# A change to a kernel

A Trainium2 kernel in Tile. Each change is traced through the code before it is run; then its result is given, and at the end why.

## The inputs

From the reference program:

~~~python
D_MODEL = 1024
BATCH = 1
SEQ = 128
DEPTH = 2
DEC_BATCH = 1
DEC_SEQ = 512
PAST_LEN = 128
N_GROUPS = 4
GROUP_W = D_MODEL // N_GROUPS
HEAD_DIM = 64
CONV_CH = GROUP_W
CONV_WIDTH = 3
SGU_W = GROUP_W
SGU_HEADS = SGU_W // HEAD_DIM
CHUNK = 128
MLA_HEADS = 4
MLA_NOPE = 64
MLA_ROPE = 32
MLA_V = GROUP_W // MLA_HEADS
MLA_Q_LORA = D_MODEL // 4
MLA_KV_LORA = D_MODEL // 8
SWA_HEADS = GROUP_W // HEAD_DIM
SWA_KV_HEADS = 2
SWA_GROUP = SWA_HEADS // SWA_KV_HEADS
SWA_WINDOW = 128
SWA_BLOCK = 128
Q_BLOCK = 128
MLP_HIDDEN = 4 * D_MODEL
GRID_W = 64
ROPE_THETA = 10000.0
EPS = 1e-6
N_MOD = 6
IN_COLS = 3 * CONV_CH + 2 * SGU_W + MLA_Q_LORA + MLA_KV_LORA + MLA_ROPE + (SWA_HEADS + 2 * SWA_KV_HEADS) * HEAD_DIM
MLA_SCALE = (MLA_NOPE + MLA_ROPE) ** -0.5
SWA_SCALE = HEAD_DIM ** -0.5
NEG_INF = -1e30
kernel_name = 'hybrid_flow_prefix_step'
~~~

The reference program's inputs, by name, type and shape:

~~~text
x_prompt: float32 [1, 128, 1024]
x_sample: float32 [1, 512, 1024]
cache_mla_ckv: float32 [1, 2, 128, 128]
cache_mla_kpe: float32 [1, 2, 128, 32]
cache_swa_k: float32 [1, 2, 128, 2, 64]
cache_swa_v: float32 [1, 2, 128, 2, 64]
c: float32 [1, 1024]
c_ctx: float32 [1024]
w_ada: float32 [2, 1024, 6144]
b_ada: float32 [2, 6144]
norm1: float32 [2, 1024]
norm2: float32 [2, 1024]
w_in: float32 [2, 1024, 2208]
conv_w: float32 [2, 3, 256]
sgu_norm: float32 [2, 256]
sgu_w: float32 [2, 4, 128, 128]
sgu_b: float32 [2, 4, 128]
mla_q_norm: float32 [2, 256]
mla_w_q_up: float32 [2, 256, 384]
mla_kv_norm: float32 [2, 128]
mla_w_kv_up: float32 [2, 128, 512]
swa_sink: float32 [2, 4]
w_out: float32 [2, 1024, 1024]
mlp_w1: float32 [2, 1024, 4096]
mlp_w2: float32 [2, 4096, 1024]
final_norm: float32 [1024]
~~~

## The kernel

This version passes the check below. Parts that the changes do not touch are left out, as marked.

~~~python
from contextlib import ExitStack
import numpy as np
import concourse.bass as bass
import concourse.tile as tile
from concourse import mybir
from concourse._compat import with_exitstack
from concourse.masks import make_identity
F32 = mybir.dt.float32
F32R = mybir.dt.float32r
BF16 = mybir.dt.bfloat16
AF = mybir.ActivationFunctionType
ALU = mybir.AluOpType
AX = mybir.AxisListType
PSUM = bass.MemoryType.PSUM
D = 1024
KT = 8
LAT = 512
CTX = 128
TOK = LAT + CTX
DEPTH = 2
HID = 4096
EPS = 1e-6
MLA_SCALE = 96 ** -0.5
SWA_SCALE = 0.125
GELU_C = 0.044715
ADA_PLAN = ((4, 4, 4), 1, (0,) * 8, (1,1,1,0,0,0,0,0))
K_FIRST = (0, 1, 2, 3, 4, 5, 6, 7)
NORM_AT = (3, 4, 5, 6)
CB_AT = 2
NB = 4
POOLED = (0, 1, 2, 3)
C1 = ((1, 1), )
C2 = ((1, 1, 0), (1, 0, 0))
SIDE = ()
ORDER2 = ("sgu", "up", "ckv", "cq", "kpe", "k", "q", "v")
GELU_S = float(np.sqrt(2.0 / np.pi))
HALVES = ((0, 384), (384, 256))
REGIONS = (((0, 384, 0),), ((384, 128, 0), (512, 128, 1)))
U_SQ, U_SK, U_AC, U_AX, U_AB = 0, 2, 3, 5, 7
U_W1 = 9
U_W2 = 41
N_UNITS = 73
V_BADA, V_N1, V_N2, V_QN, V_CW, V_SB, V_END = 0, 48, 56, 64, 66, 72, 76
R_KV, R_SG, R_SINK, R_END = 0, 128, 384, 388
@with_exitstack
def step_kernel(ctx, tc, xT, wf, wt, wt3, wo1, wo2, wq, wkvs, wada, wnat, wnat2, vec, rows, fnorm, cvec, cache, kpec,
                masks, rope_s, rope_q, rope_k, o_y, o_ckv, o_kpe, o_k, o_v):
    nc = tc.nc
    const = ctx.enter_context(tc.tile_pool(name="const", bufs=1))
    lay = ctx.enter_context(tc.tile_pool(name="lay", bufs=1))
    pool_a = ctx.enter_context(tc.tile_pool(name="pa", bufs=12))
    pool_b = ctx.enter_context(tc.tile_pool(name="pb", bufs=6))
    pool_p = ctx.enter_context(tc.tile_pool(name="pp", bufs=5))
    pool_t = ctx.enter_context(tc.tile_pool(name="pt", bufs=3))
    rawp = ctx.enter_context(tc.tile_pool(name="raw", bufs=3))
    hlp = ctx.enter_context(tc.tile_pool(name="hl", bufs=4))
    t2 = ctx.enter_context(tc.tile_pool(name="t2", bufs=3))
    sm = ctx.enter_context(tc.tile_pool(name="sm", bufs=2))
    mm = ctx.enter_context(tc.tile_pool(name="mm", bufs=2, space=PSUM))
    fl = ctx.enter_context(tc.tile_pool(name="fl", bufs=2, space=PSUM))
    s2 = ctx.enter_context(tc.tile_pool(name="s2", bufs=2, space=PSUM))
    uid = [0]
    def nm(s):
        uid[0] += 1
        return f"{s}_{uid[0]}"
    turn = [0]
    def bank(s="bk", which=None):
        if which is None:
            which = turn[0]
            turn[0] ^= 1
        return (mm, fl)[which].tile([128, 512], F32, tag=("mm", "fl")[which], name=nm(s))
    def bank2(s="bk2"):
        return s2.tile([128, 2, 512], F32, tag="s2", name=nm(s))
    def ta(shape, s, dt=F32R):
        return pool_a.tile(shape, dt, tag="a", name=nm(s))
    def tb(shape, s, dt=F32R):
        return pool_b.tile(shape, dt, tag="b", name=nm(s))
    def tp(shape, s):
        return pool_p.tile(shape, F32, tag="p", name=nm(s))
    def tt(shape, s, dt=F32R):
        return pool_t.tile(shape, dt, tag="t", name=nm(s))
    def pair():
        return [ta([128, 2, TOK], "y") for _ in range(2)]
    def tmp2(shape, s):
        return t2.tile(shape, F32, tag="t2", name=nm(s))
    def f(ap):
        return ap.bitcast(F32)
    x = const.tile([128, KT, TOK], F32, name="x")
    cb = const.tile([128, 2, D], F32, name="cb")
    cs = const.tile([128, 2, KT], F32, name="cs")
    nc.sync.dma_start(out=cs, in_=cvec)
    vecs = []
    for l in range(DEPTH):
        vecs.append(const.tile([128, V_END], F32, name=f"vec{l}"))
    nc.sync.dma_start(out=vecs[0], in_=vec[0])
    for k in range(0, KT, 2):
        nc.scalar.dma_start(out=x[:, k:k + 2, :], in_=xT[:, k:k + 2, :])
    ident = const.tile([128, 128], F32, name="ident")
    make_identity(nc, ident)
    ones = const.tile([128, 1], F32, name="ones")
    nc.vector.memset(ones, 1.0)
    mhalf = const.tile([128, 8], F32, name="mhalf")
    nc.gpsimd.memset(mhalf, -0.5)
    fn = const.tile([128, KT], F32, name="fn")
    msk = const.tile([128, 768], BF16, name="msk")
    rq = const.tile([128, TOK], F32, name="rq")
    def late_consts():
        wide = tt([128, 768], "wide", F32)
        nc.sync.dma_start(out=wide, in_=masks)
        nc.vector.tensor_copy(msk, wide)
        nc.sync.dma_start(out=vecs[1], in_=vec[1])
        nc.sync.dma_start(out=rq, in_=rope_q)
        nc.sync.dma_start(out=fn, in_=fnorm)
    ce = const.tile([128, 2, KT], F32, name="ce")
    nc.scalar.activation(ce, cs, AF.Exp, scale=-1.0)
    nc.vector.tensor_scalar_add(ce, ce, 1.0)
    nc.vector.reciprocal(ce, ce)
    nc.vector.tensor_mul(cs, cs, ce)
    def broadcast_c():
        for g in range(2):
            for j in range(2):
                ps = bank("cb")
                for i in range(4):
                    k = 4 * j + i
                    nc.tensor.matmul(ps[:, 128 * i:128 * (i + 1)], lhsT=cs[:, g, k:k + 1].to_broadcast([128, 128]),
                                     rhs=ident, start=True, stop=True)
                nc.scalar.copy(cb[:, g, 512 * j:512 * (j + 1)], ps)
    modt = [const.tile([128, 2, 48], F32, name=f"mod{l}") for l in range(DEPTH)]
    mods = [[modt[l][:, g, :] for g in range(2)] for l in range(DEPTH)]
    gains = [[[const.tile([128, KT], F32, name=f"gain{l}{g}{n}") for n in range(2)] for g in range(2)]
             for l in range(DEPTH)]
    def ada_tile(l, ct, pool=None):
        raw = pool([128, D], "adaw", F32) if pool else rawp.tile([128, D], F32, tag="raw", name=nm("adaw"))
        nc.sync.dma_start(out=raw, in_=wada[l, ct])
        junk = bank2("junk").rearrange("p a b -> p (a b)")
        for g in range(2):
            nc.vector.tensor_tensor_reduce(
                out=raw if g else junk, in0=raw, in1=cb[:, g, :], op0=ALU.mult, op1=ALU.add, scale=1.0,
                scalar=vecs[l][:, V_BADA + ct:V_BADA + ct + 1], accum_out=mods[l][g][:, ct:ct + 1])
        v, k = divmod(ct, KT)
        if v in (1, 4):
            gain(l, v // 4, k, 1)
    def gain(l, n, k, w):
        base, c0 = (V_N1, V_N2)[n], (KT, 4 * KT)[n] + k
        for g in range(2):
            nc.vector.scalar_tensor_tensor(
                out=gains[l][g][n][:, k:k + w], in0=mods[l][g][:, c0:c0 + w], scalar=1.0,
                in1=vecs[l][:, base + k:base + k + w], op0=ALU.add, op1=ALU.mult)
    class AdaRows:
        def __init__(self, k0, nk):
            self.k0, self.nk = k0, nk
            self.ps = bank2("adar") if nk == 4 else bank("adar").rearrange("p (v n) -> p v n", v=2)
        def step(self, k, raw):
            w = 128 * self.nk
            for v in range(2):
                nc.tensor.matmul(self.ps[0:2, v, :], lhsT=cs[:, :, k], rhs=raw[:, w * v:w * v + w],
                                 start=(k == 0 and (v == 0 or self.nk == 4)),
                                 stop=(k == KT - 1 and (v == 1 or self.nk == 4)))
        def finish(self):
            k0, nk = self.k0, self.nk
            r = ta([128, 2, 128 * nk], "adas", F32)
            nc.scalar.copy(r[0:2], self.ps[0:2])
            pt = bank("adat")
            for v in range(2):
                for k in range(nk):
                    c0 = 2 * (nk * v + k)
                    nc.tensor.transpose(pt[:, c0:c0 + 2], r[0:2, v, 128 * k:128 * k + 128], ident[0:2, 0:2])
            for v in range(2):
                c0 = KT * v + k0
                nc.vector.tensor_tensor(
                    out=modt[0][:, :, c0:c0 + nk].rearrange("p g k -> p k g"),
                    in0=pt[:, 2 * nk * v:2 * nk * (v + 1)].rearrange("p (k g) -> p k g", g=2),
                    in1=vecs[0][:, V_BADA + c0:V_BADA + c0 + nk].unsqueeze(2).to_broadcast([128, nk, 2]), op=ALU.add)
            gain(0, 0, k0, nk)
    def ada_stream():
        for v in range(2, 6):
            for k in range(KT):
                yield 0, v * KT + k
        for ct in range(48):
            yield 1, ct
    ada_it = ada_stream()
    ada_block = [0]
    def ada_steps(n, pool=None):
        for _ in range(n):
            t = next(ada_it, None)
            if t is not None:
                ada_tile(*t, pool)
    def load_unit(src, n=1024, pool=False):
        raw = rawp.tile([128, 1024], F32, tag="raw", name=nm("raw"))
        nc.sync.dma_start(out=raw[:, :n], in_=src)
        hl = hlp.tile([128, 2, 1024], F32R, tag="hl", name=nm("hl"))
        nc.scalar.copy(hl[:, 0, :n], raw[:, :n])
        (nc.gpsimd if pool else nc.vector).tensor_sub(hl[:, 1, :n], raw[:, :n], f(hl[:, 0, :n]))
        return hl
    def transpose(out, src):
        nc.tensor.transpose(out, src, ident)
    def mm3(out, lhs, rhs, start, stop):
        nc.tensor.matmul(out, lhsT=lhs[0], rhs=rhs[0], start=start, stop=False)
        nc.tensor.matmul(out, lhsT=lhs[0], rhs=rhs[1], start=False, stop=False)
        nc.tensor.matmul(out, lhsT=lhs[1], rhs=rhs[0], start=False, stop=stop)
    def split(h_out, l_out, src):
        nc.scalar.copy(h_out, src)
        nc.vector.tensor_sub(l_out, src, f(h_out))
    class Norm:
        def __init__(self):
            self.rb = None
            self.s = tp([128, TOK], "ss")
        def add(self, k, t0, n, pool=False):
            if k == 0:
                nc.scalar.activation(self.s[:, t0:t0 + n], x[:, k, t0:t0 + n], AF.Square)
                return
            sq = tmp2([128, 384], "sq")
            nc.scalar.activation(sq[:, :n], x[:, k, t0:t0 + n], AF.Square)
            (nc.gpsimd if pool else nc.vector).tensor_add(self.s[:, t0:t0 + n], self.s[:, t0:t0 + n], sq[:, :n])
        def rstd(self, half):
            for rb in self.rstd_steps(half):
                pass
            return rb
        def rstd_steps(self, half):
            t0, n = HALVES[half]
            nt = n // 128
            two = bank2("rb")
            rb, ps = two[:, 0, :], two[:, 1, :]
            for i in range(nt):
                nc.tensor.matmul(ps[:, i:i + 1], lhsT=self.s[:, t0 + 128 * i:t0 + 128 * (i + 1)],
                                 rhs=ones, start=True, stop=True)
            st = sm.tile([128, 2, 4], F32, tag="nst", name=nm("nst"))
            nc.vector.tensor_scalar(out=st[:, 0, :nt], in0=ps[:, :nt], scalar1=1.0 / D, scalar2=EPS,
                                    op0=ALU.mult, op1=ALU.add)
            nc.gpsimd.tensor_tensor(out=st[:, 1, :nt], in0=st[:, 0, :nt], in1=mhalf[:, :nt], op=ALU.pow)
            yield rb
            for i in range(nt):
                nc.tensor.matmul(rb[:, 128 * i:128 * (i + 1)],
                                 lhsT=st[:, 1, i:i + 1].to_broadcast([128, 128]), rhs=ident,
                                 start=True, stop=True)
            yield rb
    def first_modulate():
        h = [ta([128, 2, TOK], "h") for _ in range(KT)]
        ar = AdaRows(0, 4)
        norm = Norm()
        for k in range(KT):
            for t0, n in HALVES:
                norm.add(k, t0, n)
        nrb = tp([128, TOK], "rbs")
        ts = [None] * KT
        for i in range(3):
            two = ta([128, 2, TOK], "xr", F32)
            ts[2 * i], ts[2 * i + 1] = two[:, 0, :], two[:, 1, :]
        ts[6], ts[7] = tp([128, TOK], "xr"), tp([128, TOK], "xr")
        def norm_steps():
            for half, (t0, n) in enumerate(HALVES):
                for rb in norm.rstd_steps(half):
                    yield
                nc.scalar.copy(nrb[:, t0:t0 + n], rb[:, :n])
            for k in range(KT):
                nc.vector.tensor_mul(ts[k], x[:, k, :], nrb)
            yield
        with tc.manual_schedule(engines={mybir.EngineType.PE}):
            steps = norm_steps()
            for k in range(KT):
                raw = (tb if k % 2 == 0 or k >= 6 else tt)([128, D], "adan", F32)
                nc.sync.dma_start(out=raw, in_=wnat[k])
                ar.step(k, raw)
                if k in NORM_AT:
                    next(steps)
            next(steps)
            ar.finish()
            ar = AdaRows(4, 2)
            for k in range(0, KT, 2):
                raw = tb([128, 2, 512], "adan", F32)
                nc.sync.dma_start(out=raw, in_=wnat2[:, k:k + 2, :])
                if k == CB_AT:
                    broadcast_c()
                for i in range(2):
                    ar.step(k + i, raw[:, i, :])
            ar.finish()
        for k in (6, 7):
            ada_tile(0, k, tb)
            ada_tile(0, KT + k, tb)
        for k in K_FIRST:
            t = ts[k]
            for t0, n, g in ((0, LAT, 0), (LAT, CTX, 1)):
                nc.scalar.activation(t[:, t0:t0 + n], t[:, t0:t0 + n], AF.Identity,
                                     scale=gains[0][g][0][:, k:k + 1], bias=mods[0][g][:, k:k + 1])
            nc.scalar.copy(h[k][:, 0, :], t)
            nc.vector.tensor_sub(h[k][:, 1, :], t, f(h[k][:, 0, :]))
        late_consts()
        return h
    class Modulate:
        def __init__(self, norm, l, which):
            self.norm, self.l, self.which, self.sh = norm, l, which, (0, 24)[which]
            self.h, self.rb = [None] * KT, [None] * 2
        def step(self, half, k):
            if half == 0:
                self.h[k] = ta([128, 2, TOK], "h")
            if k == 0:
                self.rb[half] = self.norm.rstd(half)
            b0 = HALVES[half][0]
            t = tmp2([128, 384], "mt")
            for t0, n, g in REGIONS[half]:
                o = t0 - b0
                nc.vector.scalar_tensor_tensor(
                    out=t[:, o:o + n], in0=x[:, k, t0:t0 + n], scalar=gains[self.l][g][self.which][:, k:k + 1],
                    in1=self.rb[half][:, o:o + n], op0=ALU.mult, op1=ALU.mult)
            for t0, n, g in REGIONS[half]:
                o = t0 - b0
                shift = mods[self.l][g][:, self.sh + k:self.sh + k + 1]
                hh = self.h[k][:, 0, t0:t0 + n]
                nc.scalar.activation(hh, t[:, o:o + n], AF.Identity, bias=shift)
                nc.vector.scalar_tensor_tensor(
                    out=self.h[k][:, 1, t0:t0 + n], in0=t[:, o:o + n], scalar=shift,
                    in1=f(hh), op0=ALU.add, op1=ALU.subtract)
    class Final:
        def __init__(self, norm):
            self.norm, self.rb, self.h = norm, [None] * 2, None
        def step(self, half, k):
            t0, n = HALVES[half]
            if k == 0:
                self.rb[half] = self.norm.rstd(half)
            if k % 2 == 0:
                self.y = ta([128, 2, 384], "yo", F32)
            nc.vector.scalar_tensor_tensor(out=self.y[:, k % 2, :n], in0=x[:, k, t0:t0 + n], scalar=fn[:, k:k + 1],
                                           in1=self.rb[half][:, :n], op0=ALU.mult, op1=ALU.mult)
            if k % 2:
                (nc.sync if k % 4 == 1 else nc.scalar).dma_start(out=o_y[:, k - 1:k + 1, t0:t0 + n],
                                                                 in_=self.y[:, :, :n])
    def act(h, k, t0, n):
        return h[k][:, 0, t0:t0 + n], h[k][:, 1, t0:t0 + n]
    def gate_add(ps, m, half, l, gate, norm):
        b0 = HALVES[half][0]
        for t0, n, g in REGIONS[half]:
            nc.vector.scalar_tensor_tensor(
                out=x[:, m, t0:t0 + n], in0=ps[:, t0 - b0:t0 - b0 + n],
                scalar=mods[l][g][:, gate + m:gate + m + 1], in1=x[:, m, t0:t0 + n],
                op0=ALU.mult, op1=ALU.add)
        if norm is not None:
            norm.add(m, *HALVES[half], m < 6)
    def layer(l, h, next_norm, nxt):
        vl = vecs[l]
        row = lay.tile([128, R_END], F32, tag="row", name=nm("row"))
        nc.sync.dma_start(out=row, in_=rows[l].partition_broadcast(128))
        nsink = lay.tile([128, 4], F32, tag="nsink", name=nm("nsink"))
        nc.vector.tensor_scalar_mul(nsink, row[:, R_SINK:R_SINK + 4], -1.0)
        sink = row[:, R_SINK:R_SINK + 4]
        def tm_block(srcs, kn, cols, evac):
            seq = (0, 1, 2, 3)
            us = {i: load_unit(srcs[i], kn * cols) for i in seq}
            ks = [i * kn + k for i in seq for k in range(kn)]
            if l == 0:
                ada_steps(ADA_PLAN[0][ada_block[0]], tt)
                ada_block[0] += 1
            for tiles in ((0, 1, 2), (3, 4)):
                if len(tiles) == 3:
                    pss = {t: bank("tm") for t in tiles}
                else:
                    two = bank2("tm")
                    pss = {t: two[:, i, :] for i, t in enumerate(tiles)}
                for i in seq:
                    u = us[i]
                    for t in tiles:
                        for k in range(kn):
                            kk = i * kn + k
                            mm3(pss[t][:, :cols], act(h, kk, 128 * t, 128),
                                (u[:, 0, k * cols:(k + 1) * cols], u[:, 1, k * cols:(k + 1) * cols]),
                                kk == ks[0], kk == ks[-1])
                for t in tiles:
                    evac(t, pss[t])
        st = lay.tile([128, 3, 8], F32, tag="st", name=nm("st"))
        rstd = lay.tile([128, 3, 8], F32, tag="rstd", name=nm("rstd"))
        def tm_rstd(kind, tiles, width, pre=1.0):
            a, b = tiles[0], tiles[-1] + 1
            nc.vector.tensor_scalar(out=st[:, kind, a:b], in0=st[:, kind, a:b], scalar1=pre / width,
                                    scalar2=EPS, op0=ALU.mult, op1=ALU.add)
            nc.gpsimd.tensor_tensor(out=rstd[:, kind, a:b], in0=st[:, kind, a:b], in1=mhalf[:, a:b], op=ALU.pow)
        def sumsq(kind, t, src):
            junk = tmp2([128, 256], "junk")
            nc.scalar.activation(junk[:, :src.shape[-1]], src, AF.Square, accum_out=st[:, kind, t:t + 1])
        cq = tb([128, 5, 256], "cq", F32)
        ckp = tb([128, 1280], "ckp", F32)
# ... lines 380 to 408 left out
        def gelu2(out, ps):
            a = tmp2([128, 256], "ga")
            nc.scalar.activation(a, ps, AF.Square)
            nc.vector.scalar_tensor_tensor(out=a, in0=a, scalar=1.0 / GELU_C, in1=ps, op0=ALU.add, op1=ALU.mult)
            nc.scalar.activation(a, a, AF.Tanh, scale=GELU_S * GELU_C)
            nc.vector.scalar_tensor_tensor(out=out, in0=a, scalar=1.0, in1=ps, op0=ALU.add, op1=ALU.mult)
        def evac_u(t, ps):
# ... lines 416 to 418 left out
            if t in (2, 4):
                tiles = (0, 1, 2) if t == 2 else (3, 4)
                tm_rstd(1, tiles, 128)
                for i in tiles:
                    nc.vector.scalar_tensor_tensor(
                        out=ckv[:, i, :], in0=ckv[:, i, :], scalar=rstd[:, 1, i:i + 1],
                        in1=row[:, R_KV:R_KV + 128], op0=ALU.mult, op1=ALU.mult)
            if t == 4:
                nc.sync.dma_start(out=o_ckv[l], in_=ckv[:, 4, :])
        kw = tb([128, 2, TOK], "kw")
        vw = tb([128, 5, 2, 2, 64], "vw")
        vctx = lay.tile([128, 128], F32, tag="vctx", name=nm("vctx"))
        slot_of = (0, 1, 3, 4)
        def evac_v(t, ps):
            sv = ps[:, 256:384].rearrange("p (n d) -> p n d", n=2)
            if t < 4:
                split(vw[:, slot_of[t], :, 0, :], vw[:, slot_of[t], :, 1, :], sv)
            else:
                nc.scalar.copy(vctx, ps[:, 256:384])
                nc.sync.dma_start(out=o_v[l], in_=vctx)
            gelu2(v_t[:, t, :], ps[:, :256])
            sumsq(2, t, v_t[:, t, :])
            if t in (2, 4):
                tiles = (0, 1, 2) if t == 2 else (3, 4)
                tm_rstd(2, tiles, 256, 0.25)
                a, b = tiles[0], tiles[-1] + 1
                nc.vector.tensor_scalar_mul(rstd[:, 2, a:b], rstd[:, 2, a:b], 0.5)
                for i in tiles:
                    nc.vector.scalar_tensor_tensor(
                        out=v_t[:, i, :], in0=v_t[:, i, :], scalar=rstd[:, 2, i:i + 1],
                        in1=row[:, R_SG:R_SG + 256], op0=ALU.mult, op1=ALU.mult)
                    split(vhl[0][:, i, :], vhl[1][:, i, :], v_t[:, i, :])
        tm_block([wt[l, 1, i] for i in range(4)], 2, 384, evac_v)
        tm_block([wt[l, 0, i] for i in range(4)], 2, 384, evac_u)
        tm_block([wt3[l, i] for i in range(4)], 2, 288, evac_q)
        ws = load_unit(wkvs[l, :, 512:1024], 512)
        wsH, wsL = (ws[:, s, 0:512].rearrange("p (h q) -> p h q", h=4) for s in range(2))
        for hd in range(4):
            ps = bank("sgu")
            d0 = 64 * hd
            mm3(ps[:, :320], (wsH[:, hd, :], wsL[:, hd, :]),
                (vhl[0][:, :, d0:d0 + 64], vhl[1][:, :, d0:d0 + 64]), True, True)
            nc.vector.scalar_tensor_tensor(
                out=u_t[:, :, d0:d0 + 64], in0=ps[:, :320].rearrange("p (t d) -> p t d", t=5),
                scalar=vl[:, V_SB + hd:V_SB + hd + 1], in1=u_t[:, :, d0:d0 + 64],
                op0=ALU.add, op1=ALU.mult)
        fillers = [wf[l, U_SK], wf[l, U_SQ], wf[l, U_SQ + 1]]
        fillers += [wf[l, un + c] for c in range(2) for un in (U_AC, U_AX, U_AB)] + [wo1[l, m] for m in range(8)]
        loaded = []
        def next_unit():
            while fillers and len(loaded) < 2:
                src = fillers.pop(0)
                loaded.append(load_unit(src, src.shape[-1]))
            return loaded.pop(0)
        def fm_tile():
            u = next_unit()
            out = []
            for t0, n in HALVES:
                ps = bank("fm", 1)
                for k in range(KT):
                    mm3(ps[:, :n], (u[:, 0, 128 * k:128 * (k + 1)], u[:, 1, 128 * k:128 * (k + 1)]),
                        act(h, k, t0, n), k == 0, k == KT - 1)
                out.append(ps)
                if t0 == 0:
                    yield
            if l == 0:
                ada_steps(ADA_PLAN[1])
            return out
        def run(gen):
            for _ in gen:
                pass
        rs = tt([128, 2, LAT], "rs", F32)
        nc.sync.dma_start(out=rs, in_=rope_s)
        cc = tp([128, 2, 128], "cc")
        nc.sync.dma_start(out=cc, in_=cache[l, :, 1:3, :])
        qw = [tb([128, 2, TOK], "qw") for _ in range(2)]
        xc = lay.tile([128, 3, 128], F32, tag="xc", name=nm("xc"))
        split(kw[:, 0, 256:384], kw[:, 1, 256:384], cc[:, 0, :])
        split(vw[:, 2, :, 0, :], vw[:, 2, :, 1, :], cc[:, 1, :].rearrange("p (n d) -> p n d", n=2))
        def qk(i):
            pss = yield from fm_tile()
            raw, tmp = tp([128, LAT], "fr"), tp([128, LAT], "ft")
            sc = -SWA_SCALE if i < 2 else 1.0
            nc.scalar.activation(raw[:, 0:384], pss[0][:, 0:384], AF.Copy, scale=sc)
            nc.scalar.activation(raw[:, 384:LAT], pss[1][:, 0:128], AF.Copy, scale=sc)
# ... lines 504 to 516 left out
        def sgu_fm():
            for c in range(2):
                for t0, n in HALVES:
                    ps = bank("sgut", 1)
                    for i in range(n // 128):
                        transpose(ps[:, 128 * i:128 * (i + 1)], u_t[:, t0 // 128 + i, 128 * c:128 * (c + 1)])
                    yield
                    nc.scalar.activation(y_sgu[c][:, 0, t0:t0 + n], ps[:, :n], AF.Copy, scale=0.5)
                    nc.vector.scalar_tensor_tensor(
                        out=y_sgu[c][:, 1, t0:t0 + n], in0=ps[:, :n], scalar=0.5,
                        in1=f(y_sgu[c][:, 0, t0:t0 + n]), op0=ALU.mult, op1=ALU.subtract)
        y_conv = pair()
        cbuf = [None] * 4
        def conv_c(c):
            pc = yield from fm_tile()
            t, y = tt([128, TOK], "ct", F32), tp([128, TOK], "cy")
            cbuf[2 * c], cbuf[2 * c + 1] = t, y
            for (t0, n), ps in zip(HALVES, pc):
                nc.scalar.copy(t[:, t0:t0 + n], ps[:, :n])
        def conv_x(c):
            t, y = cbuf[2 * c], cbuf[2 * c + 1]
            px = yield from fm_tile()
            for (t0, n), ps in zip(HALVES, px):
                nc.vector.tensor_mul(t[:, t0:t0 + n], t[:, t0:t0 + n], ps[:, :n])
            w = vl[:, V_CW + 3 * c:V_CW + 3 * c + 3]
            nc.scalar.activation(y, t, AF.Copy, scale=w[:, 1:2])
            for a, b in ((0, LAT), (LAT, TOK)):
                nc.vector.scalar_tensor_tensor(out=y[:, a + 1:b], in0=t[:, a:b - 1], scalar=w[:, 0:1],
                                               in1=y[:, a + 1:b], op0=ALU.mult, op1=ALU.add)
                nc.vector.scalar_tensor_tensor(out=y[:, a:b - 1], in0=t[:, a + 1:b], scalar=w[:, 2:3],
                                               in1=y[:, a:b - 1], op0=ALU.mult, op1=ALU.add)
        def conv_b(c):
            y = cbuf[2 * c + 1]
            pb = yield from fm_tile()
            for (t0, n), ps in zip(HALVES, pb):
                nc.vector.tensor_mul(y[:, t0:t0 + n], y[:, t0:t0 + n], ps[:, :n])
            split(y_conv[c][:, 0, :], y_conv[c][:, 1, :], y)
        y_swa = pair()
        RNG = ((0, 3), (0, 4), (1, 4), (2, 3))
        MSK = (384, 128, 128, 0)
        ORDER = ((0, 1, 2, 3), (2, 3, 4, 1))
        def finish(pv, dst, kt, r0, q0, n):
            yt = tmp2([128, 256], "yt")
            r = slice(r0, r0 + 64)
            nc.scalar.copy(yt[0:64, :n], pv[64:128, :n])
            nc.vector.tensor_add(yt[r, :n], pv[0:64, :n], yt[0:64, :n])
            split(dst[kt][r, 0, q0:q0 + n], dst[kt][r, 1, q0:q0 + n], yt[r, :n])
        PS, PTS = {}, {}
        def swa_front(i):
# ... lines 566 to 568 left out
            S = bank2("S")
            P = PS[i] = [tp([128, 512], "P") for _ in range(2)]
            a = sm.tile([128, 4, 2], F32, tag="as", name=nm("as"))
# ... lines 572 to 591 left out
        def swa_back(i):
            hq, hf = divmod(i, 2)
            n, g = divmod(hq, 2)
            P = PS.pop(i)
            PT = [tt([128, 2, 2, 256], "PT") for _ in range(2)]
# ... lines 597 to 619 left out
        def ctx_softmax(S, P, snk):
            a = sm.tile([128, 4, 4], F32, tag="ac", name=nm("ac"))
# ... lines 622 to 639 left out
        def ctx_transpose(P):
            ps = bank("ptc", 0)
            for i in range(4):
                transpose(ps[:, 128 * i:128 * i + 128], P[:, i, :])
            nc.scalar.copy(P.rearrange("p a b -> p (a b)"), ps)
        def swa_ctx_front():
            S2 = bank2("sc")
            S = [S2[:, i // 2, 128 * (i % 2):128 * (i % 2) + 128] for i in range(4)]
            for hq in range(4):
                n, g = divmod(hq, 2)
                r = slice(64 * n, 64 * n + 64)
                nc.tensor.matmul(S[hq], lhsT=xc[r, g, :], rhs=xc[r, 2, :], start=True, stop=True)
            P = PS["ctx"] = tt([128, 4, 128], "pc", F32)
            ctx_softmax(S, P, True)
            yield
        def swa_ctx_back():
            P = PS.pop("ctx")
            ctx_transpose(P)
            yield
            pv = bank("pvc", 0).rearrange("p (n q) -> p n q", n=4)
            for hq in range(4):
                n, g = divmod(hq, 2)
                nc.tensor.matmul(pv[64 * g:64 * g + 64, n, :], lhsT=vctx[:, 64 * n:64 * n + 64],
                                 rhs=P[:, hq, :], start=True, stop=True)
            for n in range(2):
                split(y_swa[n][:, 0, LAT:], y_swa[n][:, 1, LAT:], pv[:, n, :])
        def out_tile(m, half, parts, nrm):
            t0, n = HALVES[half]
            ps = bank("out", 1)
            for i, (k, u, c0) in enumerate(parts):
                mm3(ps[:, :n], (u[:, 0, c0:c0 + 128], u[:, 1, c0:c0 + 128]), act(ys, k, t0, n),
                    i == 0, i == len(parts) - 1)
            gate_add(ps, m, half, l, 16, nrm)
        def parts1(u):
            return [(k, u, 128 * k) for k in range(6)]
        def out1(m):
            parts = parts1(next_unit())
            out_tile(m, 0, parts, None)
            if m < NB:
                yield
                out_tile(m, 1, parts, None)
            if l == 0:
                ada_steps(ADA_PLAN[3][m])
        up = {}
        cqT = [ta([128, 2, TOK], "cqT") for _ in range(2)]
        def mla_cq():
            for c in range(2):
                for t0, n in HALVES:
                    ps = bank("cqt", 0)
                    for i in range(n // 128):
                        transpose(ps[:, 128 * i:128 * (i + 1)], cq[:, t0 // 128 + i, 128 * c:128 * (c + 1)])
                    g = vl[:, V_QN + c:V_QN + c + 1]
                    nc.scalar.activation(cqT[c][:, 0, t0:t0 + n], ps[:, :n], AF.Copy, scale=g)
                    nc.vector.scalar_tensor_tensor(
                        out=cqT[c][:, 1, t0:t0 + n], in0=ps[:, :n], scalar=g, in1=f(cqT[c][:, 0, t0:t0 + n]),
                        op0=ALU.mult, op1=ALU.subtract)
                    yield
        ckvT = ta([128, 2, TOK], "ckvT")
        ckx = lay.tile([128, 2, 128], F32R, tag="ckx", name=nm("ckx"))
        kx = lay.tile([128, 4, 128], F32, tag="kx", name=nm("kx"))
        qx = lay.tile([128, 4, 128], F32, tag="qx", name=nm("qx"))
        vm = [ta([128, 5, 2, 2, 64], "vm") for _ in range(2)]
        vmx = lay.tile([128, 256], F32, tag="vmx", name=nm("vmx"))
        kk = [tb([128, 2, TOK], "kk") for _ in range(2)]
        NOPE = (slice(0, 64), slice(64, 128))
        ROPE = (slice(64, 128), slice(0, 64))
# ... lines 706 to 748 left out
        def mla_k(pair):
            w = tuple(up["kv"][:, s, 128 * pair:128 * pair + 128] for s in range(2))
            for t0, n in HALVES:
                ps = bank("kup", 0)
                mm3(ps[:, :n], w, (ckvT[:, 0, t0:t0 + n], ckvT[:, 1, t0:t0 + n]), True, True)
                for i in range(2):
                    r = NOPE[i]
                    split(kk[i][r, 0, t0:t0 + n], kk[i][r, 1, t0:t0 + n], ps[r, :n])
                yield
            ps = bank("kx", 0)
            mm3(ps[:, 0:128], w, (ckx[:, 0, :], ckx[:, 1, :]), True, True)
            for i in range(2):
                nc.scalar.copy(kx[NOPE[i], 2 * pair + i, :], ps[NOPE[i], 0:128])
            yield
# ... lines 763 to 786 left out
        def mla_front(i):
            hd, hf = divmod(i, 2)
            ke, qq = kk[hd % 2], qqs[hd]
            P = PS[i] = [tp([128, TOK], "Pm") for _ in range(2)]
            a = sm.tile([128, 4, 2], F32, tag="as", name=nm("as"))
            for j in range(2):
                c = 2 * hf + j
                S = bank2("S")
# ... lines 795 to 804 left out
        def mla_back(i):
            hd, hf = divmod(i, 2)
            P = PS.pop(i)
            PT = [tt([128, 2, 2, 256], "PTm") for _ in range(3)]
# ... lines 809 to 828 left out
        def mla_ctx_front():
            S = bank2("sc")[:, 0, :].rearrange("p (h k) -> p h k", h=4)
            for hd in range(4):
                nc.tensor.matmul(S[:, hd, :], lhsT=qx[:, hd, :], rhs=kx[:, hd, :], start=True, stop=True)
            P = PS["ctx"] = tp([128, 4, 128], "pc")
            ctx_softmax(S, P, False)
            yield
        def mla_ctx_back():
            P = PS.pop("ctx")
            ctx_transpose(P)
            yield
            pv = bank("pvc", 0).rearrange("p (n q) -> p n q", n=4)
            for hd in range(4):
                r0 = 64 * (hd % 2)
                nc.tensor.matmul(pv[r0:r0 + 64, hd // 2, :], lhsT=vmx[:, 64 * hd:64 * hd + 64],
                                 rhs=P[:, hd, :], start=True, stop=True)
            for n in range(2):
                split(y_mla[n][:, 0, LAT:], y_mla[n][:, 1, LAT:], pv[:, n, :])
        qqs = [None] * 4
        def q_pair(pair):
            for i in range(2):
                qqs[2 * pair + i] = (tb if pair == 0 else ta)([128, 2, LAT], "qq")
            yield from mla_q(pair, qqs[2 * pair:2 * pair + 2])
        y_mla = []
# ... lines 853 to 866 left out
        def pairs(fronts, backs, fill, counts):
            run(fronts[0])
            for i, back in enumerate(backs):
                if i + 1 < len(fronts):
                    run(fronts[i + 1])
                n = counts[i % len(counts)]
                for z in range(len(n)):
                    for _ in range(n[z]):
                        next(fill, None)
                    next(back, None)
                run(back)
        def load_up():
            up["kv"] = load_unit(wkvs[l, :, 0:512], 512)
            up["q"] = load_unit(wq[l])
            yield
        later = dict(sgu=sgu_fm, up=load_up, ckv=mla_ckv, cq=mla_cq, kpe=mla_kpe, k=lambda: mla_k(0),
                     q=lambda: q_pair(0), v=mla_v)
        run(qk(2))
        run(qk(0))
# ... lines 886 to 889 left out
        for piece in ORDER2:
            if piece in later:
                run(later.pop(piece)())
        y_mla.extend(tb([128, 2, TOK], "ymla") for _ in range(2))
        ys = y_conv + y_sgu + y_swa + y_mla
        def side2():
            for m in range(8):
                yield from out1(m)
                yield
        def second():
            run(mla_k(1))
            run(q_pair(1))
            yield from mla_front(4)
# ... lines 903 to 907 left out
        mod = Modulate(norm2, l, 1)
        uo = [load_unit(wo2[l, i]) for i in range(2)]
        def parts2(m):
            return [(6 + k, uo[m // 4], 512 * k + 128 * (m % 4)) for k in range(2)]
        def out2(m, half, parts):
            out_tile(m, half, parts, norm2)
        for m in range(8):
            out2(m, 0, parts2(m))
        for m in range(NB):
            out2(m, 1, parts2(m))
        done = 0
        for m in range(NB, 8):
            out2(m, 1, parts1(load_unit(wo1[l, m], 768)) + parts2(m))
            while m > NB and done * (7 - NB) < 6 * (m - NB):
                mod.step(0, done)
                done += 1
        mod.step(0, 6)
        mod.step(0, 7)
        h2 = mod.h
        def mlp1_tile(u, ui, half):
            t0, n = HALVES[half]
            ps = bank("w1")
            for k in range(KT):
                mm3(ps[:, :n], (u[:, 0, 128 * k:128 * (k + 1)], u[:, 1, 128 * k:128 * (k + 1)]),
                    act(h2, k, t0, n), k == 0, k == KT - 1)
            r, q = tp([128, 384], "rr")[:, :n], tp([128, 384], "rq")[:, :n]
            hh = ui[:, 0, t0:t0 + n]
            nc.scalar.activation(r, ps[:, :n], AF.Relu)
            nc.gpsimd.tensor_mul(q, r, r)
            nc.scalar.activation(hh, r, AF.Square)
            nc.vector.tensor_sub(ui[:, 1, t0:t0 + n], q, f(hh))
        def mlp1(j):
            ut = [(ta if j % 2 == 0 else tb)([128, 2, TOK], "u") for _ in range(4)]
            if j == 0:
                us = [load_unit(wf[l, U_W1 + i], pool=i in POOLED) for i in range(4)]
                for half in range(2):
                    for i in range(4):
                        mlp1_tile(us[i], ut[i], half)
                        if half == 0 and i == 0:
                            for k in range(KT):
                                mod.step(1, k)
            else:
                for i in range(4):
                    u = load_unit(wf[l, U_W1 + 4 * j + i])
                    for half in range(2):
                        mlp1_tile(u, ut[i], half)
                    if l == 0:
                        ada_steps(2 if j == 1 else 1)
            return ut
        def mlp2_tile(ut, u, m, half, nrm):
            t0, n = HALVES[half]
            ps = bank("w2")
            for k in range(4):
                c0 = 256 * k + 128 * (m % 2)
                mm3(ps[:, :n], (u[:, 0, c0:c0 + 128], u[:, 1, c0:c0 + 128]), act(ut, k, t0, n), k == 0, k == 3)
            gate_add(ps, m, half, l, 40, nrm)
        def mlp2(j, ut):
            if j < 7:
                for i in range(4):
                    u = load_unit(wf[l, U_W2 + 4 * j + i])
                    for m in (2 * i, 2 * i + 1):
                        for half in range(2):
                            mlp2_tile(ut, u, m, half, None)
                    if l == 0:
                        ada_steps(1)
            else:
                us = [load_unit(wf[l, U_W2 + 4 * j + i]) for i in range(4)]
                for m in range(8):
                    mlp2_tile(ut, us[m // 2], m, 0, next_norm)
                for m in range(8):
                    mlp2_tile(ut, us[m // 2], m, 1, next_norm)
                    if m >= 2:
                        nxt.step(0, m - 2)
                for half, k in ((0, 6), (0, 7)) + tuple((1, k) for k in range(KT)):
                    nxt.step(half, k)
        prev = mlp1(0)
        for j in range(8):
            cur = prev
            if j < 7:
                prev = mlp1(j + 1)
            mlp2(j, cur)
    h = first_modulate()
    for l in range(DEPTH):
        norm = Norm()
        nxt = Modulate(norm, l + 1, 0) if l + 1 < DEPTH else Final(norm)
        layer(l, h, norm, nxt)
        h = nxt.h
def _rope(dim):
    rows = LAT // 64
    row = np.repeat(np.arange(rows, dtype=np.float32), 64)
    col = np.tile(np.arange(64, dtype=np.float32), rows)
    half = dim // 2
    inv = (np.float32(10000.0) ** (-np.arange(0, half, 2, dtype=np.float32) / np.float32(half))).astype(np.float32)
    ar, ac = row[:, None] * inv[None], col[:, None] * inv[None]
    ang = np.concatenate([ar, ar, ac, ac], axis=-1)
    sign = np.ones(dim, np.float32)
    q = dim // 4
    sign[0:q] = -1
    sign[2 * q:3 * q] = -1
    return np.cos(ang).astype(np.float32), (np.sin(ang) * sign).astype(np.float32)
def _fm(v):
    return np.swapaxes(v.reshape(v.shape[:-1] + (-1, 128)), -1, -2)
def _units(w, kts, cols):
    return w.reshape(kts, 128, cols).transpose(1, 0, 2).reshape(128, kts * cols)
def _pack(inp):
    c = np.ascontiguousarray
# ... lines 1014 to 1019 left out
    wf = np.empty((DEPTH, N_UNITS, 128, 1024), np.float32)
    wt = np.empty((DEPTH, 2, 4, 128, 768), np.float32)
    wt3 = np.empty((DEPTH, 4, 128, 576), np.float32)
    wo1 = np.empty((DEPTH, 8, 128, 768), np.float32)
    wo2 = np.empty((DEPTH, 2, 128, 1024), np.float32)
    wq = np.empty((DEPTH, 128, 1024), np.float32)
    wkvs = np.empty((DEPTH, 128, 1024), np.float32)
# ... lines 1027 to 1061 left out
        kv = inp["mla_w_kv_up"][l].reshape(128, 4, 128)
# ... lines 1063 to 1081 left out
    a["kpec"] = c(np.tile(inp["cache_mla_kpe"][0].transpose(0, 2, 1), (1, 4, 1)))
# ... lines 1083 to 1086 left out
    nxt = np.where(j <= i, 0, big).astype(np.float32)
# ... lines 1088 to 1099 left out
_ORDER = ["xT", "wf", "wt", "wt3", "wo1", "wo2", "wq", "wkvs", "wada", "wnat", "wnat2", "vec", "rows", "fnorm", "cvec", "cache", "kpec",
          "masks", "rope_s", "rope_q", "rope_k"]
_OUTS = [(128, KT, TOK), (DEPTH, 128, 128), (DEPTH, 128, 32), (DEPTH, 128, 128), (DEPTH, 128, 128)]
def kernel(**inputs):
# ... lines 1104 to 1108 left out
    for name in _ORDER:
        arr = packed[name]
        arrays[f"in_{name}"] = arr
        args.append(nc.dram_tensor(f"in_{name}", arr.shape, mybir.dt.from_np(arr.dtype), kind="ExternalInput").ap())
    for i, shape in enumerate(_OUTS):
        args.append(nc.dram_tensor(f"out_{i}", shape, F32, kind="ExternalOutput").ap())
# ... lines 1115 to 1123 left out
~~~

## The check

Each version is built for the chip and then run in the instruction-level simulator with its race detector on. The run must end, and the outputs must be finite and agree with the reference within bounds. A version can fail by a data race, a semaphore race, a deadlock, NaN or inf, wrong values, a read of memory that it has not written, or a refusal by the build. The simulator fills memory that was never written with NaN and refuses most reads of bytes that still belong to an earlier tile. Tile gives a tile its slot at its first write; tiles of one tag take their slots in the order in which the code first writes them, while other ready work may be reordered; a deadlock over slots is found when the kernel is built.

## Change 1, to the kernel above

~~~diff
--- before.py
+++ after.py
@@ -25,8 +25,8 @@
 GELU_C = 0.044715
 ADA_PLAN = ((4, 4, 4), 1, (0,) * 8, (1,1,1,0,0,0,0,0))
 K_FIRST = (0, 1, 2, 3, 4, 5, 6, 7)
-NORM_AT = (3, 4, 5, 6)
-CB_AT = 2
+NORM_AT = (2, 3, 4)
+XR_POOL = (4, 5, 6, 7)
 NB = 4
 POOLED = (0, 1, 2, 3)
 C1 = ((1, 1), )
@@ -107,7 +107,7 @@
     def late_consts():
         wide = tt([128, 768], "wide", F32)
         nc.sync.dma_start(out=wide, in_=masks)
-        nc.vector.tensor_copy(msk, wide)
+        tc.keep_in_program_order(nc.vector.tensor_copy(msk, wide))
         nc.sync.dma_start(out=vecs[1], in_=vec[1])
         nc.sync.dma_start(out=rq, in_=rope_q)
         nc.sync.dma_start(out=fn, in_=fnorm)
@@ -129,9 +129,13 @@
     mods = [[modt[l][:, g, :] for g in range(2)] for l in range(DEPTH)]
     gains = [[[const.tile([128, KT], F32, name=f"gain{l}{g}{n}") for n in range(2)] for g in range(2)]
              for l in range(DEPTH)]
-    def ada_tile(l, ct, pool=None):
+    def ada_load(l, ct, pool=None):
         raw = pool([128, D], "adaw", F32) if pool else rawp.tile([128, D], F32, tag="raw", name=nm("adaw"))
         nc.sync.dma_start(out=raw, in_=wada[l, ct])
+        return raw
+    def ada_tile(l, ct, pool=None, raw=None):
+        if raw is None:
+            raw = ada_load(l, ct, pool)
         junk = bank2("junk").rearrange("p a b -> p (a b)")
         for g in range(2):
             nc.vector.tensor_tensor_reduce(
@@ -185,13 +189,19 @@
             t = next(ada_it, None)
             if t is not None:
                 ada_tile(*t, pool)
-    def load_unit(src, n=1024, pool=False):
-        raw = rawp.tile([128, 1024], F32, tag="raw", name=nm("raw"))
-        nc.sync.dma_start(out=raw[:, :n], in_=src)
+    def load_raw(src):
+        n = src.shape[-1]
+        raw = rawp.tile([128, 1024], F32, tag="raw", name=nm("raw"))[:, :n]
+        nc.sync.dma_start(out=raw, in_=src)
+        return raw
+    def convert(raw, pool=False):
+        n = raw.shape[-1]
         hl = hlp.tile([128, 2, 1024], F32R, tag="hl", name=nm("hl"))
-        nc.scalar.copy(hl[:, 0, :n], raw[:, :n])
-        (nc.gpsimd if pool else nc.vector).tensor_sub(hl[:, 1, :n], raw[:, :n], f(hl[:, 0, :n]))
+        nc.scalar.copy(hl[:, 0, :n], raw)
+        (nc.gpsimd if pool else nc.vector).tensor_sub(hl[:, 1, :n], raw, f(hl[:, 0, :n]))
         return hl
+    def load_unit(src, pool=False):
+        return convert(load_raw(src), pool)
     def transpose(out, src):
         nc.tensor.transpose(out, src, ident)
     def mm3(out, lhs, rhs, start, stop):
@@ -234,58 +244,79 @@
                                  lhsT=st[:, 1, i:i + 1].to_broadcast([128, 128]), rhs=ident,
                                  start=True, stop=True)
             yield rb
-    def first_modulate():
+    def first_modulate(srcs):
         h = [ta([128, 2, TOK], "h") for _ in range(KT)]
-        ar = AdaRows(0, 4)
         norm = Norm()
-        for k in range(KT):
-            for t0, n in HALVES:
-                norm.add(k, t0, n)
         nrb = tp([128, TOK], "rbs")
         ts = [None] * KT
         for i in range(3):
             two = ta([128, 2, TOK], "xr", F32)
             ts[2 * i], ts[2 * i + 1] = two[:, 0, :], two[:, 1, :]
         ts[6], ts[7] = tp([128, TOK], "xr"), tp([128, TOK], "xr")
+        nat = [(tb if k % 2 == 0 or k >= 6 else tt)([128, D], "adan", F32) for k in range(KT)]
+        us = []
+        def modulate(k):
+            t = ts[k]
+            for t0, n, g in ((0, LAT, 0), (LAT, CTX, 1)):
+                nc.scalar.activation(t[:, t0:t0 + n], t[:, t0:t0 + n], AF.Identity,
+                                     scale=gains[0][g][0][:, k:k + 1], bias=mods[0][g][:, k:k + 1])
+            nc.scalar.copy(h[k][:, 0, :], t)
+            nc.vector.tensor_sub(h[k][:, 1, :], t, f(h[k][:, 0, :]))
         def norm_steps():
             for half, (t0, n) in enumerate(HALVES):
                 for rb in norm.rstd_steps(half):
                     yield
                 nc.scalar.copy(nrb[:, t0:t0 + n], rb[:, :n])
             for k in range(KT):
-                nc.vector.tensor_mul(ts[k], x[:, k, :], nrb)
-            yield
-        with tc.manual_schedule(engines={mybir.EngineType.PE}):
+                (nc.gpsimd if k in XR_POOL else nc.vector).tensor_mul(ts[k], x[:, k, :], nrb)
+            yield
+        engines = {mybir.EngineType.PE, mybir.EngineType.DVE, mybir.EngineType.Activation, mybir.EngineType.Pool,
+                   mybir.EngineType.SP}
+        with tc.manual_schedule(engines=engines):
+            for k in range(KT):
+                nc.sync.dma_start(out=nat[k], in_=wnat[k])
+            for k in range(KT):
+                for t0, n in HALVES:
+                    norm.add(k, t0, n)
+                if k == 3:
+                    broadcast_c()
+            ar = AdaRows(0, 4)
             steps = norm_steps()
             for k in range(KT):
-                raw = (tb if k % 2 == 0 or k >= 6 else tt)([128, D], "adan", F32)
-                nc.sync.dma_start(out=raw, in_=wnat[k])
-                ar.step(k, raw)
+                ar.step(k, nat[k])
                 if k in NORM_AT:
                     next(steps)
             next(steps)
+            raws = [load_raw(srcs[0])]
+            ar2 = AdaRows(4, 2)
+            nat2 = []
+            for k in range(0, KT, 2):
+                nat2.append(tb([128, 2, 512], "adan", F32))
+                nc.sync.dma_start(out=nat2[-1], in_=wnat2[:, k:k + 2, :])
+            w6 = [ada_load(0, c, tb) for c in (6, KT + 6)]
+            raws.append(load_raw(srcs[1]))
+            w7 = [ada_load(0, c, tb) for c in (7, KT + 7)]
             ar.finish()
-            ar = AdaRows(4, 2)
+            modulate(0)
             for k in range(0, KT, 2):
-                raw = tb([128, 2, 512], "adan", F32)
-                nc.sync.dma_start(out=raw, in_=wnat2[:, k:k + 2, :])
-                if k == CB_AT:
-                    broadcast_c()
                 for i in range(2):
-                    ar.step(k + i, raw[:, i, :])
-            ar.finish()
-        for k in (6, 7):
-            ada_tile(0, k, tb)
-            ada_tile(0, KT + k, tb)
-        for k in K_FIRST:
-            t = ts[k]
-            for t0, n, g in ((0, LAT, 0), (LAT, CTX, 1)):
-                nc.scalar.activation(t[:, t0:t0 + n], t[:, t0:t0 + n], AF.Identity,
-                                     scale=gains[0][g][0][:, k:k + 1], bias=mods[0][g][:, k:k + 1])
-            nc.scalar.copy(h[k][:, 0, :], t)
-            nc.vector.tensor_sub(h[k][:, 1, :], t, f(h[k][:, 0, :]))
-        late_consts()
-        return h
+                    ar2.step(k + i, nat2[k // 2][:, i, :])
+            us.append(convert(raws[0]))
+            for k in range(1, 4):
+                modulate(k)
+            ar2.finish()
+            us.append(convert(raws[1]))
+            modulate(4)
+            modulate(5)
+            ada_tile(0, 6, raw=w6[0])
+            ada_tile(0, KT + 6, raw=w6[1])
+            us.append(convert(load_raw(srcs[2])))
+            modulate(6)
+            ada_tile(0, 7, raw=w7[0])
+            ada_tile(0, KT + 7, raw=w7[1])
+            us.append(convert(load_raw(srcs[3])))
+            modulate(7)
+        return h, us
     class Modulate:
         def __init__(self, norm, l, which):
             self.norm, self.l, self.which, self.sh = norm, l, which, (0, 24)[which]
@@ -335,16 +366,16 @@
                 op0=ALU.mult, op1=ALU.add)
         if norm is not None:
             norm.add(m, *HALVES[half], m < 6)
-    def layer(l, h, next_norm, nxt):
+    def layer(l, h, next_norm, nxt, us):
         vl = vecs[l]
         row = lay.tile([128, R_END], F32, tag="row", name=nm("row"))
         nc.sync.dma_start(out=row, in_=rows[l].partition_broadcast(128))
         nsink = lay.tile([128, 4], F32, tag="nsink", name=nm("nsink"))
-        nc.vector.tensor_scalar_mul(nsink, row[:, R_SINK:R_SINK + 4], -1.0)
+        tc.keep_in_program_order(nc.vector.tensor_scalar_mul(nsink, row[:, R_SINK:R_SINK + 4], -1.0))
         sink = row[:, R_SINK:R_SINK + 4]
-        def tm_block(srcs, kn, cols, evac):
+        def tm_block(srcs, kn, cols, evac, us=None):
             seq = (0, 1, 2, 3)
-            us = {i: load_unit(srcs[i], kn * cols) for i in seq}
+            us = us or [load_unit(s) for s in srcs]
             ks = [i * kn + k for i in seq for k in range(kn)]
             if l == 0:
                 ada_steps(ADA_PLAN[0][ada_block[0]], tt)
@@ -448,10 +479,12 @@
                         out=v_t[:, i, :], in0=v_t[:, i, :], scalar=rstd[:, 2, i:i + 1],
                         in1=row[:, R_SG:R_SG + 256], op0=ALU.mult, op1=ALU.mult)
                     split(vhl[0][:, i, :], vhl[1][:, i, :], v_t[:, i, :])
-        tm_block([wt[l, 1, i] for i in range(4)], 2, 384, evac_v)
+        tm_block([wt[l, 1, i] for i in range(4)], 2, 384, evac_v, us)
+        if l == 0:
+            late_consts()
         tm_block([wt[l, 0, i] for i in range(4)], 2, 384, evac_u)
         tm_block([wt3[l, i] for i in range(4)], 2, 288, evac_q)
-        ws = load_unit(wkvs[l, :, 512:1024], 512)
+        ws = load_unit(wkvs[l, :, 512:1024])
         wsH, wsL = (ws[:, s, 0:512].rearrange("p (h q) -> p h q", h=4) for s in range(2))
         for hd in range(4):
             ps = bank("sgu")
@@ -468,7 +501,7 @@
         def next_unit():
             while fillers and len(loaded) < 2:
                 src = fillers.pop(0)
-                loaded.append(load_unit(src, src.shape[-1]))
+                loaded.append(load_unit(src))
             return loaded.pop(0)
         def fm_tile():
             u = next_unit()
@@ -876,7 +909,7 @@
                     next(back, None)
                 run(back)
         def load_up():
-            up["kv"] = load_unit(wkvs[l, :, 0:512], 512)
+            up["kv"] = load_unit(wkvs[l, :, 0:512])
             up["q"] = load_unit(wq[l])
             yield
         later = dict(sgu=sgu_fm, up=load_up, ckv=mla_ckv, cq=mla_cq, kpe=mla_kpe, k=lambda: mla_k(0),
@@ -917,7 +950,7 @@
             out2(m, 1, parts2(m))
         done = 0
         for m in range(NB, 8):
-            out2(m, 1, parts1(load_unit(wo1[l, m], 768)) + parts2(m))
+            out2(m, 1, parts1(load_unit(wo1[l, m])) + parts2(m))
             while m > NB and done * (7 - NB) < 6 * (m - NB):
                 mod.step(0, done)
                 done += 1
@@ -986,11 +1019,12 @@
             if j < 7:
                 prev = mlp1(j + 1)
             mlp2(j, cur)
-    h = first_modulate()
+    h, us = first_modulate([wt[0, 1, i] for i in range(4)])
     for l in range(DEPTH):
         norm = Norm()
         nxt = Modulate(norm, l + 1, 0) if l + 1 < DEPTH else Final(norm)
-        layer(l, h, norm, nxt)
+        layer(l, h, norm, nxt, us)
+        us = None
         h = nxt.h
 def _rope(dim):
     rows = LAT // 64
~~~

### Trace

1. The diff, hunk by hunk.
- Constants: `NORM_AT` goes from (3, 4, 5, 6) to (2, 3, 4); `CB_AT` goes; `XR_POOL = (4, 5, 6, 7)` is added.
- `late_consts`: the copy `msk <- wide` is wrapped in `tc.keep_in_program_order`.
- `ada_tile` is split into `ada_load` (DMA to tag "b", "t" or "raw") and the reduce part.
- `load_unit` is split into `load_raw` (tag "raw", 3 slots) and `convert` (tag "hl", 4 slots).
- `first_modulate(srcs)`: weight tiles `nat` are made up front; modulation becomes `modulate(k)`; the manual block covers PE, DVE, Activation, Pool and SP; `broadcast_c` moves into the norm loop; `ar2`, `nat2`, `w6`, `w7` and four `us` are interleaved.
- `layer`: takes `us`; `nsink` is wrapped; `tm_block` takes `us`; `late_consts` runs after the first block of layer 0.
- Callers drop the width argument of `load_unit`. The main loop passes `us`, then None.

2. Widths of `load_raw`. `n = src.shape[-1]`: `wt` gives 768 = 2*384, `wt3` gives 576 = 2*288, `wkvs[l, :, 512:1024]` gives 512, `wo1` gives 768, `wf` and `wq` give 1024. These equal the old arguments. `convert` reads `raw.shape[-1]` from the already sliced AP, so both halves of `hl` receive n columns.

3. Tag "b" (6 slots). `nat` takes k = 0, 2, 4, 6, 7, which is five; `nat2[0]` is the sixth. `nat2[1..3]` need the slots of `nat[0]`, `nat[2]`, `nat[4]`; `w6` needs those of `nat[6]` and `nat[7]`. All are read by `ar.step(k, nat[k])`, which stands earlier on PE. `w7` needs `nat2[0]` and `nat2[1]`, whose readers `ar2.step` stand later in the code but on PE. Could SP, stopped at `w7[0]`, block PE? PE needs `nat2[0..3]`, whose DMAs stand ahead of `w7` on SP, and `ar.finish` needs nothing later from SP. PE can advance and the slots are freed, so no cycle arises here.

4. Tag "raw" (3 slots). `srcs[0]`, `srcs[1]` and `srcs[2]` take three. `srcs[3]` reuses the slot of `raws[0]`, read by `convert(raws[0])` earlier. Tag "hl": four conversions, four slots, held for the first `tm_block`. No fifth one is asked for inside the manual block. Tag "t": `nat[1]`, `nat[3]`, `nat[5]` fill three slots and end with their `ar.step`; the `ada_steps` tiles follow.

5. PSUM of the block. `broadcast_c` uses four tiles alternating tags "mm" and "fl", each emptied by `nc.scalar.copy(cb...)`. `ar` holds one of the two "s2" slots until `ar.finish`. The first `rb` takes the other. The second `rb` needs the first one's release, which comes after `nc.scalar.copy(nrb[:, t0:t0 + n], rb[:, :n])` for half 0. Whether that copy is issued before the second `bank2("rb")` depends on how the generator advances, so it is counted next.

6. Resumptions of `norm_steps`. The body is: for each of two halves, `for rb in norm.rstd_steps(half): yield`, then the copy to `nrb`; after both halves, `for k in range(KT): (...).tensor_mul(ts[k], x[:, k, :], nrb)`, then a last `yield`. `rstd_steps` has two `yield rb` statements. Yields in order: half 0 first, half 0 second, half 1 first, half 1 second, last. Five `next` calls are needed to reach the last one and so issue the multiplications.

7. The calls in the changed code: the loop has `if k in NORM_AT: next(steps)`, and one `next(steps)` follows it.
- k = 0, 1: none.
- k = 2: the `ps` matmuls of half 0, `st` and the pow; stops at yield 1.
- k = 3: the `rb` matmuls of half 0; stops at yield 2.
- k = 4: the copy to `nrb[:, 0:384]`, then `ps`, `st` and the pow of half 1; stops at yield 3.
- k = 5, 6, 7: none.
- after the loop: the `rb` matmuls of half 1; stops at yield 4.
The old code made 4 + 1 = 5 calls; this one makes 3 + 1 = 4. The "s2" question of step 5 closes, since the half 0 copy is issued at k = 4 before the second `bank2`.

8. Is there a fifth resumption elsewhere? After `next(steps)` come `raws = [load_raw(srcs[0])]`, `ar2`, `nat2`, `w6`, `w7`, `ar.finish()` and `modulate(0)`. None of the remaining lines names `steps`. Leaving the function only closes the suspended generator; code after the yield does not run. So `nrb[:, 384:640]` is never written, and none of the eight `tensor_mul(ts[k], ...)` is issued.

9. Does anything else write `ts[k]`? `ts[0..5]` are halves of three new `ta` tiles named "xr"; `ts[6]` and `ts[7]` are `tp` tiles. The only other writer is `modulate`: `nc.scalar.activation(t[:, t0:t0 + n], t[:, t0:t0 + n], AF.Identity, scale=..., bias=...)`, which reads `t` as its input. For k = 0, that reads `ts[0][:, 0:512]` before any write of that tile. Those bytes are either untouched SBUF or an earlier tenant's. The in-place write comes only with that same instruction and cannot supply its own input. This is certain on every schedule.

10. Remaining places. `XR_POOL` would give GpSimd multiplications whose operands `ts`, `x` and `nrb` are all in SBUF, which is legal under the GpSimd rule in the Trainium skill's "PSUM — Partial Sum Buffer"; they are never issued anyway. `ada_tile(0, 6, raw=w6[0])` reads `cb`, written by `broadcast_c` at k = 3 of the norm loop. `gain(0, 0, k0, nk)` in `ar.finish` precedes `modulate(0)`, and `ar2.finish` (k = 4, 5) precedes `modulate(4)`.

11. `late_consts` after the first `tm_block`: that block's `ada_steps(4, tt)` uses ct 16 to 19 of layer 0, hence `vecs[0]`. `vecs[1]` is first needed after the 32 layer 0 tiles. `evac_v` shows no read of `msk`, `rq` or `fn`. `nsink` reads `row` after its DMA on both layers. The left-out `evac_q`, `evac_u` and `ctx_softmax` are not needed for the verdict.

12. Forecast: the slot and bank questions close, but the generator is resumed four times where five are needed. The first `modulate(0)` activation should then meet a source tile with no writer. NaN in `h` and the outputs would be only a consequence of that read, so the read of unwritten memory ranks first.

Verdict before the run: it reads memory that it has not written, or goes out of bounds (chance of passing: 3 in 100).

### Result

The version read memory that it had not written, or went out of bounds.

~~~text
RuntimeError: Attempt to read data for sbuf tensor xr_11_142 (id: 38) accessed memory that's uninitialized
~~~

## Trying a fix

Steps 6 to 9 found this: `xr_11` in the message's `xr_11_142` is the first "xr" tile, `ts[0]` and `ts[1]`, read by `modulate(0)`. The shortened `NORM_AT` set it off. A fourth in-loop resumption at k = 5 supplies the missing step and keeps the early start.

~~~diff
--- before.py
+++ after.py
@@ -26,5 +26,5 @@
 ADA_PLAN = ((4, 4, 4), 1, (0,) * 8, (1,1,1,0,0,0,0,0))
 K_FIRST = (0, 1, 2, 3, 4, 5, 6, 7)
-NORM_AT = (2, 3, 4)
+NORM_AT = (2, 3, 4, 5)
 XR_POOL = (4, 5, 6, 7)
 NB = 4
~~~

Resumption at k = 5 issues the second `rb` matmuls; the call after the loop then copies `nrb[:, 384:640]` and issues all eight multiplications before `modulate(0)`. Tag "p" holds four of five tiles; tag "a" needs at most twelve: eight "h", three "xr" and one "adas". The second `rb` follows the first one's copy in program order. The remaining risk is a fault in the five-engine order or the moved `late_consts` that the early stop hid. Chance of passing: 88 in 100.

The patched version passed the check.

The pass confirms that five resumptions were needed and that the moved `late_consts` and the five-engine order hid no second fault in this check; the patched version was not run on a chip. The patch cures the fault: the second half's copy and the products are now issued. Of the change it gives up only the shortening of `NORM_AT`. The count for tag "a" above left out the "adas" tile of `ar2.finish()`: thirteen tiles share the 12 slots, and the first "adas" tile is done before the last of them, `h[7]`, is written. A second `next(steps)` after the loop would also supply the count. No run tested any one hunk alone.

## Why change 1 failed

A generator emits only the instructions up to the yield at which it last stopped; work that stands between its last two yields needs as many resumptions as there are yields. The rule comes from Python's generator behaviour in the code. Before the change, four points in `NORM_AT` and the call after the loop made the five.

A chip would be harmed too: the code never computes the normalised input, so `h` would be built from leftover SBUF bytes (not run).

The trace in hindsight. Steps 6 to 9 decided it, and they hold. The message settles step 9's open alternative for the first tile, "either untouched SBUF or an earlier tenant's": in tag "a", which has 12 slots, only the "adas" tile of `ar.finish()` is first written before `modulate(0)`, so that tile could take a slot that no earlier tile had used, and by the message the bytes were unwritten. The failing version got past the build, where a deadlock over slots is found, so the slot conclusions of steps 3 to 5 hold in that respect. The patched version then ran to the end and passed, so nothing behind the read failed the check. Step 11 set the left-out lines aside and the verdict did not rest on them.

To carry over. When a change alters the yields of a generator that emits instructions, or the points that advance it, count the yields against the resumptions, and check that every statement whose instructions are needed is still reached.
